# A change to a kernel

A Trainium2 kernel in raw Bass. Each change is traced through the code before it is run; then its result is given, and at the end why.

## The inputs

From the reference program:

~~~python
D_MODEL = 1024
BATCH = 1
SEQ = 256
DEPTH = 2
N_A_LAYERS = DEPTH // 2
N_B_LAYERS = DEPTH - N_A_LAYERS
A_HEADS = 4
A_QK_DIM = D_MODEL // 2 // A_HEADS
A_V_DIM = D_MODEL // A_HEADS
A_CHUNK = 64
GATE_SOFTCAP = 15.0
A_IN_DIM = 2 * A_HEADS * A_QK_DIM + 2 * A_HEADS * A_V_DIM + 2 * A_HEADS
B_GROUPS = ((128, 1), (512, 4), (2048, 16))
N_GROUPS = len(B_GROUPS)
B_HEAD_DIM = 64
B_HEADS = D_MODEL // B_HEAD_DIM
B_BLOCK = 128
REL_BUCKETS = 32
REL_MAX_DIST = 2048
D_FF = 2816
CONV_WIDTH = 3
EPS = 1e-6
kernel_name = "yoco_mlstm_dilated_attn_convffn"
_drawn_inputs = setup_inputs
def setup_inputs(seed: int = 0) -> dict:
    key = jax.random.key(seed)
    ks = jax.random.split(key, 20)
    f32 = jnp.float32
    nrm = lambda k, s, sc: jax.random.normal(k, s, f32) * sc
    att_w = N_GROUPS * B_HEADS * B_HEAD_DIM
    return {
        "x": nrm(ks[0], (BATCH, SEQ, D_MODEL), 1.0),
        "a_norm_g": 1.0 + nrm(ks[1], (N_A_LAYERS, D_MODEL), 0.02),
        "a_w_in": nrm(ks[2], (N_A_LAYERS, D_MODEL, A_IN_DIM), D_MODEL ** -0.5),
        "a_b_if": jnp.concatenate([nrm(ks[3], (N_A_LAYERS, A_HEADS), 0.1),
                                   3.0 + 3.0 * jax.random.uniform(ks[4], (N_A_LAYERS, A_HEADS), f32)], axis=-1),
        "a_hnorm_g": 1.0 + nrm(ks[5], (N_A_LAYERS, A_HEADS, A_V_DIM), 0.02),
        "a_w_out": nrm(ks[6], (N_A_LAYERS, A_HEADS * A_V_DIM, D_MODEL), (A_HEADS * A_V_DIM) ** -0.5),
        "kv_norm_g": 1.0 + nrm(ks[7], (D_MODEL,), 0.02),
        "w_kv": nrm(ks[8], (D_MODEL, 2 * att_w), D_MODEL ** -0.5),
        "b_norm_g": 1.0 + nrm(ks[9], (N_B_LAYERS, D_MODEL), 0.02),
        "b_w_q": nrm(ks[10], (N_B_LAYERS, D_MODEL, att_w), D_MODEL ** -0.5),
        "b_w_out": nrm(ks[11], (N_B_LAYERS, B_HEADS * B_HEAD_DIM, D_MODEL), (B_HEADS * B_HEAD_DIM) ** -0.5),
        "rel_bias": nrm(ks[12], (REL_BUCKETS, N_GROUPS * B_HEADS), 0.5),
        "f_norm_g": 1.0 + nrm(ks[13], (DEPTH, D_MODEL), 0.02),
        "f_w_up": nrm(ks[14], (DEPTH, D_MODEL, 2 * D_FF), D_MODEL ** -0.5),
        "f_conv_w": nrm(ks[15], (DEPTH, CONV_WIDTH, 2 * D_FF), CONV_WIDTH ** -0.5),
        "f_conv_b": nrm(ks[16], (DEPTH, 2 * D_FF), 0.01),
        "f_w_down": nrm(ks[17], (DEPTH, D_FF, D_MODEL), D_FF ** -0.5),
        "final_norm_g": 1.0 + nrm(ks[18], (D_MODEL,), 0.02),
    }
def setup_inputs(seed=0):
    import zlib
    import numpy as np
    out = dict(_drawn_inputs(seed))
    spreads = {}
    factors = {'a_hnorm_g': 4.619,
     'kv_norm_g': 8.0,
     'b_norm_g': 8.0,
     'f_norm_g': 2.861,
     'f_conv_b': 5.929,
     'final_norm_g': 2.901}
    for name, (base, spread) in spreads.items():
        noise = np.random.default_rng([zlib.crc32(name.encode()), seed]).standard_normal(out[name].shape)
        drawn = base * np.exp(spread * noise) if base else spread * noise
        out[name] = __import__('jax').numpy.asarray(drawn.astype(out[name].dtype))
    for name, factor in factors.items():
        out[name] = (out[name] * factor).astype(out[name].dtype)
    return out
~~~

## The kernel

This version passes the check below. Parts that the changes do not touch are left out, as marked.

~~~python
from contextlib import ExitStack
import concourse.bass as bass
import numpy as np
from concourse import mybir
P = 128
D = 1024
S = 256
KD = D // P
NT = S // P
CW = 256
SLOT = KD * CW
RING = 3
AH, DK, DV = 4, 128, 256
# ... lines 14 to 16 left out
NG, BH, DH = 3, 16, 64
HB = CW // DH
NHB = BH // HB
EPS = 1e-6
CAP = 15.0
BUCKETS, MAXD = 32, 2048
GROUPS = ((128, 1), (512, 4), (2048, 16))
DIST = 384
# ... lines 25 to 28 left out
U_QKV, U_BOUT = 50, 86
# ... lines 30 to 33 left out
T_QKV, T_BOUT = 42, 78
T_UP1, T_DOWN1 = 82, 104
E_UP0, E_QKV, E_UP1, E_END = 24, 68, 140, 184
# ... lines 37 to 40 left out
BODY = (("q", 1), ("k", 1), ("q", 2), ("k", 2), ("v", 0), ("v", 1), ("v", 2), ("q", 0), ("k", 0))
U_BODY = 52
# ... lines 43 to 58 left out
def build(nc, xT, vectors, b_if, a_w_in, a_w_out, w_kv, b_w_q, b_w_out, rel_bias, f_w_up,
          f_w_down, onehot, mask, group, out):
    ctx = ExitStack()
    with ctx:
        sems = {}
        def sem(name):
            sems[name] = ctx.enter_context(nc.semaphore(name))
            return sems[name]
        at = [(int(nc.sbuf_base) + 63) // 64 * 64]
        def place(name, shape, dt=F32, arena=None):
            cur = at if arena is None else arena
            n = 4
            for s in shape[1:]:
                n *= s
            t = nc.alloc_sbuf_tensor_at(name, shape, dt, offset=cur[0])
            cur[0] += (n + 63) // 64 * 64
            return t
        raw = [place(f"raw{s}", [P, SLOT]) for s in range(RING)]
        whi = [place(f"whi{s}", [P, KD, CW], F32R) for s in range(RING)]
        wlo = [place(f"wlo{s}", [P, KD, CW], F32R) for s in range(RING)]
        X = place("X", [P, KD, S])
# ... lines 80 to 102 stand in the diff
        hsq = place("hsq", [P, AH, 2, S], F32, ar)
        wg = place("wg", [P, KD, 2 * AH], F32, ar)
        wgh = place("wgh", [P, KD, 2 * AH], F32R, ar)
        wgl = place("wgl", [P, KD, 2 * AH], F32R, ar)
        gtm = place("gtm", [P, NT, 2 * AH], F32, ar)
        qT = place("qT", [P, AH, S], F32, ar)
        kT = place("kT", [P, AH, S], F32, ar)
        Vm = place("Vm", [P, NT, AH * DV], F32, ar)
# ... lines 111 to 115 left out
        gn = place("gn", [AH, S], F32, ar)
        gc = place("gc", [AH, S], F32, ar)
        gm = place("gm", [AH, S], F32, ar)
# ... lines 119 to 124 stand in the diff
        EB = place("EB", [P, AH, S], F32, ar)
        den = place("den", [P, AH, S], F32, ar)
        dinv = place("dinv", [P, AH, S], F32, ar)
        assert ar[0] <= nc.sbuf_usable_end, ar[0]
        hroot = place("hroot", [P, AH, S], F32, [base + 2 * 8192 + 4 * 256])
        hrs = place("hrs", [P, AH, S], F32, [base + 2 * 8192 + 4 * 256 + 4096])
        ar = [base]
        hs = place("hs", [P, KF, 2, S], F32R, ar)
        ub = place("ub", [P, 4, S + 2], F32, ar)
        cb = place("cb", [P, 4, S], F32, ar)
        gb = place("gb", [P, 2, S], F32, ar)
        hb_ = place("hb", [P, 2, S], F32, ar)
# ... lines 137 to 147 stand in the diff
        lsum = place("lsum", [P, 2 * HB], F32, ar)
        linv = place("linv", [P, 2 * HB], F32, ar)
        carry = place("carry", [P, 2], F32, ar)
        assert ar[0] <= nc.sbuf_usable_end, ar[0]
        ar = [base]
        Y = place("Y", [P, KD, S], F32, ar)
        assert at[0] <= nc.sbuf_usable_end
        bank = [ctx.enter_context(nc.psum_tensor(f"bank{b}", [P, 512], F32)) for b in range(3)]
        two = [ctx.enter_context(nc.psum_tensor(f"banks{b}", [P, 1024], F32)) for b in (34, 56)]
        bank += [two[0][:, 0:512], two[0][:, 512:1024], two[1][:, 0:512], two[1][:, 512:1024]]
        bank.append(ctx.enter_context(nc.psum_tensor("bank7", [P, 512], F32)))
        bvd = nc.dram_tensor("bias_by_distance", (NG * BH, DIST), F32, kind="Internal")
        raw_in = [sem(f"raw_in{s}") for s in range(RING)]
        hi_done = [sem(f"hi_done{s}") for s in range(RING)]
        lo_done = [sem(f"lo_done{s}") for s in range(RING)]
        w_used = [sem(f"w_used{s}") for s in range(RING)]
        x_in = [sem("x_in0"), sem("x_in1")]
        v_in, c_in, g_in = sem("v_in"), sem("c_in"), sem("g_in")
        bv_out, bi_in, y_out = sem("bv_out"), [sem(f"bi_in{h}") for h in range(HB)], sem("y_out")
        consts = sem("consts")
        bt_done, bt_copied = sem("bt_done"), sem("bt_copied")
        tile_done = sem("tile_done")
# ... lines 170 to 178 left out
        root_done, rstd_done = sem("root_done"), sem("rstd_done")
# ... lines 180 to 192 left out
        mhi_done, mlo_done = sem("mhi_done"), sem("mlo_done")
        pad_done = sem("pad_done")
        t1_done, cA_done, cB_done = sem("t1_done"), sem("cA_done"), sem("cB_done")
# ... lines 196 to 204 stand in the diff
            return n // RING + i * (step // RING) if step else n // RING
        def ge(eng, s, v):
            if not (isinstance(v, int) and v <= 0):
# ... lines 208 to 213 stand in the diff
        def _(sp):
            def load(n, i, step, src, nk):
                s = n % RING
                if n >= RING:
                    sp.wait_ge(lo_done[s], rnd(n, i, step))
                sp.dma_start(raw[s][:, 0:nk * CW].rearrange("p (k c) -> p k c", c=CW),
                             src).then_inc(raw_in[s], 16)
            def cols(w, c):
                return w.rearrange("(k p) n -> p k n", p=P)[:, :, bass.ds(c, CW)]
            w_in = a_w_in[0]
            for u in range(12):
                load(U_IN + u, 0, 0, cols(w_in, u * CW), KD)
                if u == 0:
                    for half in range(2):
                        ks = slice(4 * half, 4 * half + 4)
                        sp.dma_start(X[:, ks, :], xT[:, ks, :]).then_inc(x_in[half], 16)
            for u in range(4):
                load(U_AOUT + u, 0, 0, cols(a_w_out[0], u * CW), KD)
# ... lines 232 to 246 left out
            def block_unit(n, i, step, hb, kind, g):
                w = b_w_q[0] if kind == "q" else w_kv
                load(n, i, step, cols(w, hb * CW + (g + NG * (kind == "v")) * D), KD)
            block_unit(U_QKV, 0, 0, 0, "q", 0)
            block_unit(U_QKV + 1, 0, 0, 0, "k", 0)
            with sp.Fori(0, NHB - 1) as i:
                for j, (kind, g) in enumerate(BODY):
                    block_unit(U_BODY + j, i, 9, i + 1 if j >= 7 else i, kind, g)
            for j, (kind, g) in enumerate(BODY[:7]):
                block_unit(U_BODY + 27 + j, 0, 0, NHB - 1, kind, g)
            for u in range(4):
                load(U_BOUT + u, 0, 0, cols(b_w_out[0], u * CW), KD)
# ... lines 259 to 263 left out
            sp.wait_ge(y_out, 16 * 4)
            sp.wait_ge(bv_out, 16)
        @block.gpsimd
# ... lines 267 to 283 stand in the diff
                s = n % RING
                pool.wait_ge(hi_done[s], rnd(n, i, step) + 1)
                g.tensor_tensor(wlo[s][:, :, :], raw[s][:, :].rearrange("p (k c) -> p k c", c=CW),
                                whi[s][:, :, :].bitcast(F32), ALU.subtract).then_inc(lo_done[s], 1)
            for n in range(U_IN, 6):
                if n % RING:
                    lo(n)
            pool.wait_ge(dm_exp, 2 * AH)
            g.affine_select(out=EE[:, :, 0:S], in_=EE[:, :, 0:S], compare_op=ALU.is_ge, fill=0.0,
                            base=0, pattern=[[0, AH], [1, S]], channel_multiplier=-1)\
                .then_inc(dm_done, 1)
            g.affine_select(out=EE[:, :, S:384], in_=EE[:, :, S:384], compare_op=ALU.is_ge,
                            fill=0.0, base=0, pattern=[[0, AH], [1, P]], channel_multiplier=-1)\
                .then_inc(dm_done, 1)
            with pool.Fori(0, (U_END - 7) // RING) as i:
                for n in (7, 8):
                    lo(n, i, RING)
        @block.scalar
        def _(act):
            a = nc.scalar
            def hi(n, i=0, step=0):
                s = n % RING
                act.wait_ge(raw_in[s], (rnd(n, i, step) + 1) * 16)
                if n >= RING:
                    act.wait_ge(w_used[s], rnd(n, i, step))
                a.activation(whi[s][:, :, :], raw[s][:, :].rearrange("p (k c) -> p k c", c=CW),
                             ACT.Copy).then_inc(hi_done[s], 1)
            def post(k, q, sets, i=0, dq=0):
# ... lines 312 to 317 left out
                for dst, gain in sets:
                    a.activation(dst[:, bass.ds(k, 1), 0, :], X[:, bass.ds(k, 1), :], ACT.Copy,
                                 scale=vcols[:, bass.ds(k + gain, 1)]).then_inc(xhi_done, 1)
                a.activation(sq[:, q % 2, :], X[:, bass.ds(k, 1), :].rearrange("p a t -> p (a t)"),
                             ACT.Square).then_inc(sq_done, 1)
            def warm_root():
                a.activation(wroot[:, :], epsc[:, :], ACT.Sqrt).then_inc(warm, 1)
            def root_of(s, width, b):
# ... lines 326 to 332 stand in the diff
                a.activation(sig[:, k, :], sig[:, k, :], ACT.Sigmoid).then_inc(sig_done, 1)
            def m_hi(k):
                act.wait_ge(hg_done, k + 1)
                a.activation(xsB[:, k, 0, :], hm[:, k // 2, k % 2, :], ACT.Copy)\
                    .then_inc(mhi_done, 1)
            act.dma_start(vcols[:, :], vectors).then_inc(v_in, 16)
            act.dma_start(wg[:, :, :], a_w_in[0].rearrange("(k p) n -> p k n", p=P)
                          [:, :, 12 * CW:12 * CW + 2 * AH]).then_inc(g_in, 16)
            act.dma_start(bif[:, :], b_if).then_inc(g_in, 16)
            act.dma_start(oh[:], onehot).then_inc(c_in, 16)
# ... lines 343 to 349 stand in the diff
            for k in range(KD):
                post(k, k, ((xsA, V_A),))
            hi(1)
            root_of(0, S + NT, 7)
            hi(2)
            act.wait_ge(g_in, 32)
            a.activation(wgh[:, :, :], wg[:, :, :], ACT.Copy).then_inc(wgh_done, 1)
            for u in range(12):
                if u == 3:
                    act.wait_ge(gseq, 2)
                    a.activation(gt[:, :, :], gz[:, :, :], ACT.Tanh, scale=1.0 / CAP).then_inc(gact, 1)
                    act.wait_ge(gact, 1)
                    a.activation(gp[:, :], gt[:, 1, :], ACT.Exp, scale=-CAP).then_inc(gact, 1)
                    act.wait_ge(gact, 2)
                    a.activation(gl[:, :], gp[:, :], ACT.Ln, bias=onec[0:AH, 0:1])\
                        .then_inc(gact, 1)
                    act.wait_ge(bt_copied, 1)
                    act.dma_start(bvd.ap(), bv[:, :]).then_inc(bv_out, 16)
                    act.wait_ge(gseq, 6)
                    a.activation(gx[:, :], gd[:, :], ACT.Exp).then_inc(gates_done, 1)
                if u == 5:
                    for b in range(2):
                        act.wait_ge(eb_done, b + 1)
                        a.activation(EB[:, 2 * b:2 * b + 2, :],
                                     bank[(3, 7)[b]][:, :].rearrange("p (h t) -> p h t", h=2),
                                     ACT.Copy).then_inc(eb_copied, 1)
# ... lines 376 to 381 left out
                for h in {7: (0, 1), 8: (2,), 9: (3,)}.get(u, ()):
                    act.wait_ge(den_done, h + 1)
                    a.activation(den[:, h, :], bank[7][:, 0:S], ACT.Abs).then_inc(den_abs, 1)
# ... lines 385 to 410 left out
            def ffn(layer, u_up, e_up, u_down, q0, sets, s):
                f0, p0 = 4 * PAIRS * layer, PAIRS * layer
                def first_tap(p, g):
                    for c in range(2):
# ... lines 415 to 418 left out
                        a.activation(cb[:, j, :], ub[:, j, 2:S + 2], ACT.Identity,
                                     scale=conv_col(layer, 2, ch), bias=conv_col(layer, 3, ch))\
# ... lines 421 to 443 left out
                with act.Fori(0, 3) as i:
                    hi(u_down + 3, i, 3)
                    hi(u_down + 4, i, 3)
                    for c in range(2):
                        post(i * 2 + c, q0 + c, sets, i, 2)
                    hi(u_down + 5, i, 3)
                for n in (12, 13):
                    if u_down + n < U_END:
                        hi(u_down + n)
# ... lines 453 to 455 left out
                if u_down + 14 < U_END:
                    hi(u_down + 14)
            ffn(0, U_UP0, E_UP0, U_DOWN0, 16, ((xsA, V_KV), (xsB, V_B)), 1)
# ... lines 459 to 469 stand in the diff
                    act.wait_ge(nmx_done, hb * 8 + (s + 1))
# ... lines 471 to 498 stand in the diff
            for u in range(4):
                if u == 3:
                    warm_root()
# ... lines 502 to 504 left out
                hi(U_BOUT + u + 3)
            ffn(1, U_UP1, E_UP1, U_DOWN1, 32, (), 3)
            root_of(4, S, 6)
        @block.vector
        def _(dve):
            v = nc.vector
            def lo(n, i=0, step=0):
                if n % RING or n >= U_END:
                    return
                dve.wait_ge(hi_done[0], rnd(n, i, step) + 1)
                v.tensor_tensor(wlo[0][:, :, :], raw[0][:, :].rearrange("p (k c) -> p k c", c=CW),
                                whi[0][:, :, :].bitcast(F32), ALU.subtract).then_inc(lo_done[0], 1)
# ... lines 517 to 521 left out
            def post(k, q, x0, sets, i=0, dq=0):
                for m, (dst, gain) in enumerate(sets):
                    dve.wait_ge(xhi_done, x0 + m + 1 + i * (dq * len(sets)))
                    v.scalar_tensor_tensor(dst[:, bass.ds(k, 1), 1, :], X[:, bass.ds(k, 1), :],
                                           vcols[:, bass.ds(k + gain, 1)],
                                           dst[:, bass.ds(k, 1), 0, :].bitcast(F32),
                                           ALU.mult, ALU.subtract).then_inc(xlo_done, 1)
# ... lines 529 to 532 left out
            def gated(k):
# ... lines 534 to 536 left out
                v.scalar_tensor_tensor(hk, hk, col(V_HN + k), sig[:, k, :], ALU.mult, ALU.mult)\
                    .then_inc(hg_done, 1)
            def m_lo(k):
                dve.wait_ge(mhi_done, k + 1)
                v.tensor_tensor(xsB[:, k, 1, :], hm[:, k // 2, k % 2, :],
# ... lines 542 to 548 stand in the diff
                    dve.wait_ge(w_used[n % RING], rnd(n, i, step) + 1)
                else:
                    dve.wait_ge(tile_done, m + 1)
            def residual(k, c, m, n, b, i=0, step=0):
                complete(c, m, n, i, step)
                xk = X[:, bass.ds(k, 1), :].rearrange("p a t -> p (a t)")
                v.tensor_tensor(xk, xk, bank[b][:, 0:S], ALU.add).then_inc(x_new, 1)
# ... lines 556 to 561 left out
            rstd_of(0, S + NT)
            dve.wait_ge(wgh_done, 1)
            v.tensor_tensor(wgl[:, :, :], wg[:, :, :], wgh[:, :, :].bitcast(F32), ALU.subtract)\
                .then_inc(wgl_done, 1)
            for u in range(12):
# ... lines 567 to 573 left out
                if u == 3:
                    dve.wait_ge(bt_done, 1)
                    v.tensor_copy(bv[:, :], bank[6][0:NG * BH, 0:DIST]).then_inc(bt_copied, 1)
# ... lines 577 to 590 left out
                    v.tensor_tensor(gd[:, :], gn[:, :], gm[:, :], ALU.subtract).then_inc(gseq, 1)
                if u == 5:
                    dve.wait_ge(ct_done, 1)
                    v.tensor_copy(cS[:, :, :].rearrange("p s h -> p (s h)"),
                                  bank[4][:, 0:NT * AH]).then_inc(cs_done, 1)
                    dve.wait_ge(cs_done, 1)
                    for h in range(AH):
                        dve.wait_ge(mb_done, 2 * (h // 2) + 2)
                        m = bank[5 + h // 2][:, (h % 2) * S:(h % 2 + 1) * S]
                        v.tensor_scalar(EE[:, h, 0:S], m, cS[:, 0, h:h + 1], 0.0,
                                        ALU.subtract, ALU.max).then_inc(ee_done, 1)
                        v.tensor_scalar(EE[:, h, S:384], m[:, P:S], cS[:, 1, h:h + 1], 0.0,
                                        ALU.subtract, ALU.max).then_inc(ee_done, 1)
# ... lines 604 to 610 left out
                for h in {7: (0, 1), 8: (2,), 9: (3,)}.get(u, ()):
# ... lines 612 to 615 left out
                    v.reciprocal(dinv[:, h, :], den[:, h, :]).then_inc(dinv_done, 1)
# ... lines 617 to 635 left out
                for c in range(2):
                    t = 2 * u + c
                    complete(c, T_IN + u, U_IN + u)
                    ps = bank[t % 3][:, 0:S]
# ... lines 640 to 654 left out
            def outproj(u0, t0, q0, x0, sets):
                acc_clear(q0)
                for u in range(4):
                    lo(u0 + u + 2)
                    for c in range(2):
                        residual(2 * u + c, c, t0 + u, u0 + u, c)
                    for c in range(2):
                        dve.wait_ge(x_new, q0 + 2 * u + c + 1 - KD)
                        post(2 * u + c, q0 + 2 * u + c, x0 + 2 * u + c, sets)
            outproj(U_AOUT, T_AOUT, 8, 8, ((xsA, V_F0),))
            def ffn(layer, u_up, t_up, u_down, t_down, q0, x0, sets, s):
# ... lines 666 to 673 left out
                def taps(p, g):
                    for c in range(2):
                        j = 2 * g + c
                        dve.wait_ge(t1_done, 4 * p + (f0 + j + 1))
                        v.scalar_tensor_tensor(cb[:, j, :], ub[:, j, 1:S + 1],
                                               conv_col(layer, 1, p * 2 + (KF * g + c)),
                                               cb[:, j, :], ALU.mult, ALU.add).then_inc(cA_done, 1)
                    for c in range(2):
                        j = 2 * g + c
                        dve.wait_ge(cA_done, 4 * p + (f0 + j + 1))
                        v.scalar_tensor_tensor(cb[:, j, :], ub[:, j, 0:S],
                                               conv_col(layer, 0, p * 2 + (KF * g + c)),
                                               cb[:, j, :], ALU.mult, ALU.add).then_inc(cB_done, 1)
# ... lines 687 to 720 left out
                def column(i, n, ii, step, last):
# ... lines 722 to 724 left out
                    m = 6 if last else 0
                    for c in range(2):
                        residual(i * 2 + c, c, i + t_down, n + 2, 4 + c, ii, step)
                    for c in range(2):
                        dve.wait_ge(x_new, q0 + m + c + 1 - KD + ii * (0 if last else 2))
                        post(i * 2 + c, q0 + m + c, x0 + (m + c) * len(sets), sets, ii,
                             0 if last else 2)
# ... lines 732 to 737 stand in the diff
                hb = NHB - 1 if last else i
                def evac(j, c):
                    read_qkv(n0 + j, i, step, hb * 9 + (2 + j), 2 + j, c, *BODY[j])
                def biased(s):
                    h, tt = divmod(s, 2)
                    w = P * (1 + tt)
                    dve.wait_ge(sc_done, hb * 8 + (s + 1))
                    if tt == 0:
                        dve.wait_ge(bi_in[h], hb * 16 + 16)
# ... lines 747 to 753 stand in the diff
                        scale=1.0, scalar=-3e38, op0=ALU.add, op1=ALU.max,
                        accum_out=mxx[:, s:s + 1]).then_inc(smax_done, 1)
# ... lines 756 to 783 stand in the diff
                    evac(j, 0)
                    evac(j, 1)
                biased(0)
# ... lines 787 to 814 stand in the diff
                if kind == "q":
                    o = v.scalar_tensor_tensor(
                        QT[:, g, c, :].rearrange("p (a t) -> p a t", a=NT)[:, :, ::-1],
                        ps.rearrange("p (a t) -> p a t", a=NT), DH ** -0.5,
                        rstd[:, 0:S].rearrange("p (a t) -> p a t", a=NT), ALU.mult, ALU.mult)
# ... lines 820 to 826 stand in the diff
            for u in range(2):
                if u:
                    lo(U_QKV + u + 2)
# ... lines 830 to 834 left out
            outproj(U_BOUT, T_BOUT, 24, 32, ((xsB, V_F1),))
            ffn(1, U_UP1, T_UP1, U_DOWN1, T_DOWN1, 32, 40, (), 3)
            rstd_of(4, S)
            for k in range(KD):
                v.scalar_tensor_tensor(Y[:, k, :], X[:, k, :], col(V_FIN + k), rstd[:, 0:S],
                                       ALU.mult, ALU.mult).then_inc(yn_done, 1)
        @block.tensor
        def _(pe):
            t_ = nc.tensor
            def three(ps, hi_w, lo_w, hi_x, lo_x, first, last):
                t_.matmul(ps, hi_w, hi_x, start=first, stop=False)
                t_.matmul(ps, hi_w, lo_x, start=False, stop=False)
                return t_.matmul(ps, lo_w, hi_x, start=False, stop=last)
            def unit(n, xs, banks, i=0, step=0, ks=(0, KD), ktot=KD, wait_bank=(), k_wait=None,
                     token_major=False):
                s = n % RING
                pe.wait_ge(lo_done[s], rnd(n, i, step) + 1)
# ... lines 852 to 854 left out
                for k, c in order:
# ... lines 856 to 859 left out
                    cs = slice(c * P, (c + 1) * P)
                    first, last = k == 0, k == ktot - 1
                    kk = k - k0
                    if token_major:
                        ps = bank[banks[c]][:, 0:CW]
                        t_.matmul(ps, xs[:, k, 0, cs], whi[s][:, kk, :], start=first, stop=False)
                        t_.matmul(ps, xs[:, k, 0, cs], wlo[s][:, kk, :], start=False, stop=False)
                        mm = t_.matmul(ps, xs[:, k, 1, cs], whi[s][:, kk, :], start=False,
                                       stop=last)
                    else:
                        mm = three(bank[banks[c]][:, 0:S], whi[s][:, kk, cs], wlo[s][:, kk, cs],
                                   xs[:, k, 0, :], xs[:, k, 1, :], first, last)
                    if (k, c) == order[-1]:
                        mm.then_inc(w_used[s], 1)
                    elif last:
                        mm.then_inc(tile_done, 1)
            def sums(s, b, tokens):
                pe.wait_ge(acc_done, 8 * (s + 1))
                mm = t_.matmul(bank[b][:, 0:S], ones[:], acc[:, :], start=True, stop=True)
                if tokens:
                    for tt in range(NT):
# ... lines 881 to 887 stand in the diff
                unit(U_IN + u, xsA, [t % 3, (t + 1) % 3], wait_bank=waits,
                     k_wait=(lambda k: pe.wait_ge(xlo_done, k + 1)) if u == 0 else None,
                     token_major=4 <= u < 8)
                if u == 0:
                    sums(0, 7, True)
                if u == 1:
                    pe.wait_ge(wgl_done, 1)
                    for tt in range(NT):
                        ps = bank[3][:, tt * 2 * AH:(tt + 1) * 2 * AH]
                        ts_ = slice(tt * P, (tt + 1) * P)
                        for k in range(KD):
                            t_.matmul(ps, xsA[:, k, 0, ts_], wgh[:, k, :], start=k == 0, stop=False)
                            t_.matmul(ps, xsA[:, k, 0, ts_], wgl[:, k, :], start=False, stop=False)
                            mm = t_.matmul(ps, xsA[:, k, 1, ts_], wgh[:, k, :], start=False,
                                           stop=k == KD - 1)
                    mm.then_inc(gates_ps, 1)
                if u == 2:
                    pe.wait_ge(c_in, 64)
                    t_.matmul(bank[6][0:NG * BH, 0:DIST], rb[:, :], oh[:, :], start=True,
                              stop=False)
                    t_.matmul(bank[6][0:NG * BH, 0:DIST], gs[:, :], mk[:, :], start=False,
                              stop=True).then_inc(bt_done, 1)
                    pe.wait_ge(gtm_done, 2)
                    for j in range(2):
                        for tt in range(NT):
                            mm = t_.transpose(bank[4][0:AH, j * S + tt * P:j * S + (tt + 1) * P],
                                              gtm[:, tt, j * AH:(j + 1) * AH], ident[:])
                    mm.then_inc(gtt_done, 1)
                if u == 4:
                    pe.wait_ge(gates_done, 1)
                    for st in range(NT):
                        mm = t_.transpose(bank[4][:, st * AH:(st + 1) * AH],
                                          gc[:, st * P:(st + 1) * P], ident[0:AH, 0:AH])
                    mm.then_inc(ct_done, 1)
# ... lines 922 to 924 left out
                    for h in range(AH):
                        mm = t_.matmul(bank[(3, 7)[h // 2]][:, (h % 2) * S:(h % 2 + 1) * S],
                                       sel[:, h, :], gx[:, :], start=True, stop=True)
                        if h % 2:
                            mm.then_inc(eb_done, 1)
# ... lines 930 to 938 left out
                for h in {6: (0, 1), 7: (2,), 8: (3,)}.get(u, ()):
# ... lines 940 to 946 left out
                    for c in range(2):
                        cs = slice(h * DV + c * P, h * DV + (c + 1) * P)
                        t_.matmul(b[:, c * S:(c + 1) * S], Vm[:, 0, cs], SD[:, h, 0:S],
                                  start=True, stop=False)
                        mm = t_.matmul(b[:, c * S + P:(c + 1) * S], Vm[:, 1, cs],
                                       SD[:, h, S:384], start=False, stop=True)
                    mm.then_inc(num_done, 1)
                if u in (7, 9):
                    for h in (0, 1) if u == 7 else (2, 3):
                        pe.wait_ge(hsq_done, h + 1)
                        ps = bank[3 + h // 2][:, (h % 2) * S:(h % 2 + 1) * S]
                        t_.matmul(ps, ones[:], hsq[:, h, 0, :], start=True, stop=False)
                        mm = t_.matmul(ps, ones[:], hsq[:, h, 1, :], start=False, stop=True)
                        if h % 2:
                            mm.then_inc(hss_done, 1)
            def outproj(u0, e0, xs, k_wait, q0):
                pe.wait_ge(ev_done, e0)
                for u in range(4):
                    unit(u0 + u, xs, [0, 1],
                         wait_bank=[(x_new, q0 - KD + 2 * u + c - 1) for c in range(2)] if u else (),
                         k_wait=None if u else k_wait)
# ... lines 968 to 990 left out
            outproj(U_AOUT, E_UP0, xsB, lambda k: pe.wait_ge(mlo_done, k + 1), 8)
            ffn(U_UP0, E_UP0, U_DOWN0, 0, xsA, 8, 16, 1)
            def tile_of(n, i, step, ev, u, c, kind, k_wait=None):
                s = n % RING
                if c == 0:
                    pe.wait_ge(lo_done[s], rnd(n, i, step) + 1)
                pe.wait_ge(ev_done, ev + (c - 2))
                ps = bank[(2 * u + c) % 3][:, 0:CW]
                cs = slice(c * P, (c + 1) * P)
                xs = xsB if kind == "q" else xsA
                for k in range(KD):
                    if k_wait and c == 0:
                        k_wait(k)
                    first, last = k == 0, k == KD - 1
                    if kind == "v":
                        t_.matmul(ps, xs[:, k, 0, cs], whi[s][:, k, :], start=first, stop=False)
                        t_.matmul(ps, xs[:, k, 0, cs], wlo[s][:, k, :], start=False, stop=False)
                        mm = t_.matmul(ps, xs[:, k, 1, cs], whi[s][:, k, :], start=False, stop=last)
                    else:
                        mm = three(ps, whi[s][:, k, cs], wlo[s][:, k, cs], xs[:, k, 0, :],
                                   xs[:, k, 1, :], first, last)
                mm.then_inc(w_used[s] if c else tile_done, 1)
            def block(i, step, last):
                n0 = U_BODY + (27 if last else 0)
                hb = NHB - 1 if last else i
                def tile(j, c):
                    tile_of(n0 + j, i, step, hb * 18 + (E_QKV + 2 * (2 + j)), 2 + j, c, BODY[j][0])
                def scores(s):
                    h, tt = divmod(s, 2)
                    rows = slice((h % 2) * DH, (h % 2 + 1) * DH)
                    w = P * (1 + tt)
                    if s == 0:
                        pe.wait_ge(ev_done, hb * 18 + (E_QKV + 12))
                    else:
                        pe.wait_ge(smax_done, hb * 8 + s)
                    for g in range(NG):
                        mm = t_.matmul(two[0][:, g * w:(g + 1) * w],
                                       QT[rows, g, h // 2, tt * P:(tt + 1) * P],
                                       KT[rows, g, h // 2, 0:w], start=True, stop=True)
# ... lines 1030 to 1066 stand in the diff
                scores(0)
                for m in range(6):
                    tile(4 + m // 2, m % 2)
                    scores(m + 1)
                    turned(m)
                if not last:
# ... lines 1073 to 1075 left out
                if not last:
                    tile(7, 1)
                mixed(0)
                mixed(1)
                turned(7)
                if not last:
# ... lines 1082 to 1091 stand in the diff
                            (lambda k: pe.wait_ge(xlo_done, 16 + 2 * k + 2)) if u == 0 else None)
                if u == 0:
                    sums(2, 7, True)
# ... lines 1095 to 1101 stand in the diff
    def cols(a):
        return np.asarray(a).reshape(-1, P).T
    g = {n: np.asarray(a) for n, a in inputs.items()}
    vectors = [g["a_norm_g"], g["kv_norm_g"], g["b_norm_g"], g["f_norm_g"][0], g["f_norm_g"][1],
# ... lines 1106 to 1128 left out
~~~

## The check

Each version is built for the chip and then run in the instruction-level simulator with its race detector on. The run must end, and the outputs must be finite and agree with the reference within bounds. A version can fail by a data race, a semaphore race, a deadlock, NaN or inf, wrong values, a read of memory that it has not written, or a refusal by the build. The simulator fills memory that was never written with NaN and refuses most reads of bytes that still belong to an earlier tile.

## Change 1, to the kernel above

~~~diff
--- before.py
+++ after.py
@@ -80,23 +80,15 @@
         xsA = place("xsA", [P, KD, 2, S], F32R)
         xsB = place("xsB", [P, KD, 2, S], F32R)
         ident = place("ident", [P, P])
-        anti = place("anti", [P, P])
         ones = place("ones", [P, P])
-        sel = place("sel", [AH, AH, P])
         vcols = place("vcols", [P, V_END])
         acc = place("acc", [P, S])
         sq = place("sq", [P, 2, S])
-        root = place("root", [P, S + NT])
         rstd = place("rstd", [P, S + NT])
         bif = place("bif", [AH, 2])
         epsc = place("epsc", [P, 1])
         onec = place("onec", [P, 1])
         wroot = place("wroot", [P, 1])
-        bv = place("bv", [NG * BH, DIST])
-        oh = place("oh", [BUCKETS, DIST])
-        mk = place("mk", [NG, DIST])
-        gs = place("gs", [NG, NG * BH])
-        rb = place("rb", [BUCKETS, NG * BH])
         base = at[0]
         ar = [base]
         hm = place("hm", [P, AH, 2, S], F32, ar)
@@ -119,6 +111,12 @@
         gd = place("gd", [AH, S], F32, ar)
         gx = place("gx", [AH, S], F32, ar)
         gones = place("gones", [AH, S], F32, ar)
+        sel = place("sel", [AH, AH, P], F32, ar)
+        bv = place("bv", [NG * BH, DIST], F32, ar)
+        oh = place("oh", [BUCKETS, DIST], F32, ar)
+        mk = place("mk", [NG, DIST], F32, ar)
+        gs = place("gs", [NG, NG * BH], F32, ar)
+        rb = place("rb", [BUCKETS, NG * BH], F32, ar)
         cS = place("cS", [P, NT, AH], F32, ar)
         EE = place("EE", [P, AH, 384], F32, ar)
         SD = place("SD", [P, AH, 384], F32, ar)
@@ -137,11 +135,12 @@
         ar = [base]
         QT = place("QT", [P, NG, 2, S], F32, ar)
         KT = place("KT", [P, NG, 2, S], F32, ar)
-        Va = place("Va", [P, NT, NG, CW], F32, ar)
-        PT = place("PT", [P, HB, 9, P], F32, ar)
-        Bi = place("Bi", [P, HB, NG, S], F32, ar)
+        Vh = place("Vh", [P, NT, NG, CW], F32R, ar)
+        Vl = place("Vl", [P, NT, NG, CW], F32R, ar)
+        PTh = place("PTh", [P, HB, NG, 3, P], F32R, ar)
+        PTl = place("PTl", [P, HB, NG, 3, P], F32R, ar)
+        Bi = place("Bi", [P, 2, NG, S], F32, ar)
         SB = place("SB", [P, 2, NG * S], F32, ar)
-        ohb = place("ohb", [P, NT, CW], F32, ar)
         aTs = place("aTs", [P, KD, 2, S], F32R, ar)
         nmx = place("nmx", [P, 2 * HB], F32, ar)
         mxx = place("mxx", [P, 2 * HB], F32, ar)
@@ -196,9 +195,10 @@
         silu_done, mul_done = sem("silu_done"), sem("mul_done")
         hhi_done, hlo_done = sem("hhi_done"), sem("hlo_done")
         sc_done, smax_done, nmx_done = sem("sc_done"), sem("smax_done"), sem("nmx_done")
-        exp_done, tr_done, pt_done = sem("exp_done"), sem("tr_done"), sem("pt_done")
-        pv_done, linv_done, o_done = sem("pv_done"), sem("linv_done"), sem("o_done")
-        flip_done, ahi_done, alo_done = sem("flip_done"), sem("ahi_done"), sem("alo_done")
+        exp_done, linv_done, p_done = sem("exp_done"), sem("linv_done"), sem("p_done")
+        tr_done, pthi_done, ptlo_done = sem("tr_done"), sem("pthi_done"), sem("ptlo_done")
+        vhi_done, pv_done = sem("vhi_done"), sem("pv_done")
+        ahi_done, alo_done = sem("ahi_done"), sem("alo_done")
         yn_done = sem("yn_done")
         block = ctx.enter_context(nc.Block())
         def rnd(n, i=0, step=0):
@@ -208,6 +208,16 @@
                 eng.wait_ge(s, v)
         def col(c):
             return vcols[:, c:c + 1]
+        def head_out(hb, h, part):
+            rows = slice((h % 2) * DH, (h % 2 + 1) * DH)
+            dst = aTs[rows, bass.ds(hb * 2 + h // 2, 1), part, :]\
+                .rearrange("p a (b t) -> p (a b) t", b=NT)
+            src = bank[(7, 4)[h // 2]][rows, (h % 2) * S:(h % 2 + 1) * S]\
+                .rearrange("p (b t) -> p b t", b=NT)[:, :, ::-1]
+            return dst, src
+        def n_v(n):
+            last, j = divmod(n - U_BODY, 27)
+            return last * 18 + 2 * (j - 4)
         def conv_col(layer, tap, ch):
             return vcols[:, bass.ds(ch + (V_CONV + (4 * layer + tap) * 2 * KF), 1)]
         @block.sync
@@ -267,17 +277,14 @@
         def _(pool):
             g = nc.gpsimd
             g.memset(ident[:], 0.0).then_inc(consts, 1)
-            g.memset(anti[:], 0.0).then_inc(consts, 1)
             g.memset(sel[:], 0.0).then_inc(consts, 1)
             g.memset(ones[:], 1.0).then_inc(consts, 1)
             g.memset(epsc[:], EPS).then_inc(consts, 1)
             g.memset(onec[:], 1.0).then_inc(consts, 1)
             g.memset(gones[:], 1.0).then_inc(consts, 1)
-            pool.wait_ge(consts, 7)
+            pool.wait_ge(consts, 6)
             g.affine_select(out=ident[:], in_=ident[:], compare_op=ALU.not_equal, fill=1.0, base=0,
                             pattern=[[-1, P]], channel_multiplier=1).then_inc(consts, 1)
-            g.affine_select(out=anti[:], in_=anti[:], compare_op=ALU.not_equal, fill=1.0,
-                            base=-(P - 1), pattern=[[1, P]], channel_multiplier=1).then_inc(consts, 1)
             g.affine_select(out=sel[:], in_=sel[:], compare_op=ALU.not_equal, fill=1.0, base=0,
                             pattern=[[-1, AH], [0, P]], channel_multiplier=1).then_inc(consts, 1)
             def lo(n, i=0, step=0):
@@ -326,7 +333,7 @@
                 act.wait_ge(ss_done, s + 1)
                 if s:
                     act.wait_ge(rstd_done, s)
-                a.activation(root[:, 0:width], bank[b][:, 0:width], ACT.Sqrt, bias=epsc[:, 0:1],
+                a.activation(rstd[:, 0:width], bank[b][:, 0:width], ACT.Sqrt, bias=epsc[:, 0:1],
                              scale=1.0 / D).then_inc(root_done, 1)
             def gate(k):
                 act.wait_ge(ev_done, 16 + k + 1)
@@ -343,7 +350,7 @@
             act.dma_start(mk[:], mask).then_inc(c_in, 16)
             act.dma_start(gs[:], group).then_inc(c_in, 16)
             act.dma_start(rb[:], rel_bias).then_inc(c_in, 16)
-            act.wait_ge(consts, 10)
+            act.wait_ge(consts, 8)
             warm_root()
             hi(0)
             act.wait_ge(v_in, 16)
@@ -459,11 +466,9 @@
             def block(i, step, last):
                 n0 = U_BODY + (27 if last else 0)
                 hb = NHB - 1 if last else i
-                for h in range(HB):
-                    if h == 0:
-                        act.wait_ge(bv_out, 16)
+                def load_bias(h):
                     src = bass.AP(bvd, (hb * HB + h) * DIST, [[1, P], [BH * DIST, NG], [1, S]])
-                    act.dma_start(Bi[:, h, :, :], src).then_inc(bi_in[h], 16)
+                    act.dma_start(Bi[:, h % 2, :, :], src).then_inc(bi_in[h], 16)
                 def soft(s):
                     h, tt = divmod(s, 2)
                     w = NG * P * (1 + tt)
@@ -471,28 +476,52 @@
                     a.activation(SB[:, s % 2, 0:w], SB[:, s % 2, 0:w], ACT.Exp,
                                  bias=nmx[:, s:s + 1], accum_out=lsum[:, s:s + 1])\
                         .then_inc(exp_done, 1)
-                def a_hi(c):
-                    act.wait_ge(flip_done, hb * 2 + (c + 1))
-                    a.activation(aTs[:, bass.ds(hb * 2 + c, 1), 0, :], bank[3][:, 0:S]
-                                 .rearrange("p (a t) -> p a t", a=1), ACT.Copy)\
-                        .then_inc(ahi_done, 1)
+                def v_hi(j, c):
+                    if c:
+                        act.wait_ge(w_used[(n0 + j) % RING], rnd(n0 + j, i, step) + 1)
+                    else:
+                        act.wait_ge(tile_done, hb * 9 + (T_QKV + 2 + j + 1))
+                    a.activation(Vh[:, c, BODY[j][1], :], bank[(2 * (2 + j) + c) % 3][:, 0:S],
+                                 ACT.Copy, scale=rstd[:, S + c:S + c + 1]).then_inc(vhi_done, 1)
+                def p_hi(s):
+                    h, tt = divmod(s, 2)
+                    act.wait_ge(tr_done, hb * 8 + (s + 1))
+                    a.activation(PTh[:, h, :, tt:2 * tt + 1, :],
+                                 two[1][:, 0:NG * (1 + tt) * P]
+                                 .rearrange("p (g b q) -> p g b q", g=NG, b=1 + tt), ACT.Copy)\
+                        .then_inc(pthi_done, 1)
+                def a_hi(h):
+                    act.wait_ge(pv_done, hb * HB + (h // 2 * 2 + 2))
+                    a.activation(*head_out(hb, h, 0), ACT.Copy).then_inc(ahi_done, 1)
+                act.wait_ge(bv_out, 16)
+                load_bias(0)
+                load_bias(1)
                 for j in range(4):
                     hi(n0 + j + 3, i, step)
-                for m in range(3):
-                    soft(2 * m)
-                    soft(2 * m + 1)
-                    hi(n0 + 4 + m + 3, i, step)
-                soft(6)
+                soft(0)
+                for m in range(6):
+                    v_hi(4 + m // 2, m % 2)
+                    soft(m + 1)
+                    if m in (0, 2):
+                        load_bias(m // 2 + 2)
+                    p_hi(m)
+                    if m % 2:
+                        hi(n0 + 4 + m // 2 + 3, i, step)
                 soft(7)
+                p_hi(6)
                 if not last:
                     hi(n0 + 7 + 3, i, step)
+                p_hi(7)
                 a_hi(0)
+                a_hi(1)
                 if not last:
                     hi(n0 + 8 + 3, i, step)
-                a_hi(1)
+                a_hi(2)
+                a_hi(3)
             hi(U_QKV + 3)
             root_of(2, S + NT, 7)
             hi(U_QKV + 4)
+            act.wait_ge(rstd_done, 3)
             with act.Fori(0, NHB - 1) as i:
                 block(i, 9, False)
             block(0, 0, True)
@@ -542,7 +571,7 @@
                                 xsB[:, k, 0, :].bitcast(F32), ALU.subtract).then_inc(mlo_done, 1)
             def rstd_of(s, width):
                 dve.wait_ge(root_done, s + 1)
-                v.reciprocal(rstd[:, 0:width], root[:, 0:width]).then_inc(rstd_done, 1)
+                v.reciprocal(rstd[:, 0:width], rstd[:, 0:width]).then_inc(rstd_done, 1)
                 dve.wait_ge(rstd_done, s + 1)
             def complete(c, m, n, i=0, step=0):
                 if c:
@@ -732,6 +761,7 @@
                 with dve.Fori(0, 3) as i:
                     column(i, u_down, i, 3, False)
                 column(3, u_down + 9, 0, 0, True)
+            dve.wait_ge(bv_out, 16)
             ffn(0, U_UP0, T_UP0, U_DOWN0, T_DOWN0, 16, 16, ((xsA, V_KV), (xsB, V_B)), 1)
             def block(i, step, last):
                 n0 = U_BODY + (27 if last else 0)
@@ -747,7 +777,7 @@
                     if s >= 2:
                         dve.wait_ge(tr_done, hb * 8 + (s - 1))
                     v.memset(carry[:, s % 2:s % 2 + 1], 0.0)
-                    bb = Bi[:, h, :, :] if tt else Bi[:, h, :, P:S]
+                    bb = Bi[:, h % 2, :, :] if tt else Bi[:, h % 2, :, P:S]
                     v.tensor_tensor_reduce(
                         out=SB[:, s % 2, 0:NG * w].rearrange("p (g f) -> p g f", g=NG),
                         in0=two[0][:, 0:NG * w].rearrange("p (g f) -> p g f", g=NG), in1=bb,
@@ -756,28 +786,25 @@
                     dve.wait_ge(smax_done, hb * 8 + (s + 1))
                     v.tensor_scalar(nmx[:, s:s + 1], mxx[:, s:s + 1], -1.0, None, ALU.mult)\
                         .then_inc(nmx_done, 1)
-                def pt_copy(s):
+                def normed(s):
+                    w = NG * P * (1 + s % 2)
+                    dve.wait_ge(exp_done, hb * 8 + (s + 1))
+                    v.reciprocal(linv[:, s:s + 1], lsum[:, s:s + 1]).then_inc(linv_done, 1)
+                    dve.wait_ge(linv_done, hb * 8 + (s + 1))
+                    v.tensor_scalar(SB[:, s % 2, 0:w], SB[:, s % 2, 0:w], linv[:, s:s + 1], None,
+                                    ALU.mult).then_inc(p_done, 1)
+                def p_lo(s):
                     h, tt = divmod(s, 2)
-                    w = NG * (1 + tt)
-                    dve.wait_ge(tr_done, hb * 8 + (s + 1))
-                    v.tensor_copy(PT[:, h, 3 * tt:3 * tt + w, :].rearrange("p b q -> p (b q)"),
-                                  two[1][:, 0:w * P]).then_inc(pt_done, 1)
-                def normed(h):
-                    dve.wait_ge(exp_done, hb * 8 + (2 * h + 2))
-                    v.reciprocal(linv[:, 2 * h:2 * h + 2], lsum[:, 2 * h:2 * h + 2])\
-                        .then_inc(linv_done, 1)
-                    dve.wait_ge(linv_done, hb * HB + (h + 1))
-                    dve.wait_ge(pv_done, hb * HB + (h + 1))
-                    for tt in range(NT):
-                        v.tensor_scalar(ohb[:, tt, h * DH:(h + 1) * DH],
-                                        bank[(7, 4)[h % 2]][:, tt * DH:(tt + 1) * DH],
-                                        linv[:, 2 * h + tt:2 * h + tt + 1], None, ALU.mult)\
-                            .then_inc(o_done, 1)
-                def a_lo(c):
-                    dve.wait_ge(ahi_done, hb * 2 + (c + 1))
-                    v.tensor_tensor(aTs[:, bass.ds(hb * 2 + c, 1), 1, :],
-                                    bank[3][:, 0:S].rearrange("p (a t) -> p a t", a=1),
-                                    aTs[:, bass.ds(hb * 2 + c, 1), 0, :].bitcast(F32), ALU.subtract)\
+                    dve.wait_ge(pthi_done, hb * 8 + (s + 1))
+                    v.tensor_tensor(PTl[:, h, :, tt:2 * tt + 1, :],
+                                    two[1][:, 0:NG * (1 + tt) * P]
+                                    .rearrange("p (g b q) -> p g b q", g=NG, b=1 + tt),
+                                    PTh[:, h, :, tt:2 * tt + 1, :].bitcast(F32), ALU.subtract)\
+                        .then_inc(ptlo_done, 1)
+                def a_lo(h):
+                    dve.wait_ge(ahi_done, hb * HB + (h + 1))
+                    dst, src = head_out(hb, h, 1)
+                    v.tensor_tensor(dst, src, head_out(hb, h, 0)[0].bitcast(F32), ALU.subtract)\
                         .then_inc(alo_done, 1)
                 for j in range(4):
                     lo(n0 + j + 2, i, step)
@@ -787,28 +814,31 @@
                 for m in range(6):
                     if m % 2 == 0:
                         lo(n0 + 4 + m // 2 + 2, i, step)
+                    normed(m)
                     evac(4 + m // 2, m % 2)
                     biased(m + 1)
-                    pt_copy(m)
+                    p_lo(m)
                 if not last:
                     lo(n0 + 7 + 2, i, step)
+                normed(6)
                 biased(7)
-                pt_copy(6)
+                p_lo(6)
                 if not last:
                     evac(7, 0)
+                normed(7)
+                if not last:
                     evac(7, 1)
-                normed(0)
-                normed(1)
-                pt_copy(7)
+                p_lo(7)
                 if not last:
                     lo(n0 + 8 + 2, i, step)
+                a_lo(0)
+                a_lo(1)
+                if not last:
                     evac(8, 0)
-                normed(2)
-                normed(3)
-                a_lo(0)
+                a_lo(2)
+                a_lo(3)
                 if not last:
                     evac(8, 1)
-                a_lo(1)
             def read_qkv(n, i, step, m, u, c, kind, g):
                 complete(c, m + T_QKV, n, i, step)
                 ps = bank[(2 * u + c) % 3][:, 0:S]
@@ -820,7 +850,9 @@
                 elif kind == "k":
                     o = v.tensor_tensor(KT[:, g, c, :], ps, rstd[:, 0:S], ALU.mult)
                 else:
-                    o = v.tensor_scalar(Va[:, c, g, :], ps, rstd[:, S + c:S + c + 1], None, ALU.mult)
+                    dve.wait_ge(vhi_done, (n_v(n) + c + 1) + (i * 6 if step else 0))
+                    o = v.scalar_tensor_tensor(Vl[:, c, g, :], ps, rstd[:, S + c:S + c + 1],
+                                               Vh[:, c, g, :].bitcast(F32), ALU.mult, ALU.subtract)
                 o.then_inc(ev_done, 1)
             lo(U_QKV + 2)
             rstd_of(2, S + NT)
@@ -881,7 +913,7 @@
                         mm = t_.matmul(bank[b][:, S + tt:S + tt + 1], acc[:, tt * P:(tt + 1) * P],
                                        ones[:, 0:1], start=True, stop=True)
                 mm.then_inc(ss_done, 1)
-            pe.wait_ge(consts, 10)
+            pe.wait_ge(consts, 8)
             for u in range(12):
                 t = 2 * u
                 waits = [(ev_done, t + c - 2) for c in range(2)]
@@ -1030,37 +1062,29 @@
                     mm.then_inc(sc_done, 1)
                 def turned(s):
                     tt = s % 2
-                    pe.wait_ge(exp_done, hb * 8 + (s + 1))
+                    pe.wait_ge(p_done, hb * 8 + (s + 1))
                     if s:
-                        pe.wait_ge(pt_done, hb * 8 + s)
+                        pe.wait_ge(ptlo_done, hb * 8 + s)
                     for b in range(NG * (1 + tt)):
                         mm = t_.transpose(two[1][:, b * P:(b + 1) * P],
                                           SB[:, s % 2, b * P:(b + 1) * P], ident[:])
                     mm.then_inc(tr_done, 1)
                 def mixed(h):
-                    pe.wait_ge(pt_done, hb * 8 + (2 * h + 2))
+                    pe.wait_ge(ptlo_done, hb * 8 + (2 * h + 2))
                     if h == 0:
                         pe.wait_ge(ev_done, hb * 18 + (E_QKV + 18))
-                    elif h == 1:
+                    elif h == 2:
                         pe.wait_ge(smax_done, hb * 8 + 8)
-                    else:
-                        pe.wait_ge(o_done, hb * 8 + (2 * h - 2))
-                    for tt in range(NT):
-                        blocks = [(g, 0, g) for g in range(NG)] if tt == 0 else \
-                            [(g, kt, 3 + 2 * g + kt) for g in range(NG) for kt in range(NT)]
-                        for m, (g, kt, b) in enumerate(blocks):
-                            mm = t_.matmul(bank[(7, 4)[h % 2]][:, tt * DH:(tt + 1) * DH],
-                                           PT[:, h, b, :], Va[:, kt, g, h * DH:(h + 1) * DH],
-                                           start=m == 0, stop=m == len(blocks) - 1)
+                    b, o = bank[(7, 4)[h // 2]], (h % 2) * S
+                    cs = slice(h // 2 * P, (h // 2 + 1) * P)
+                    for g in range(NG):
+                        for kt in range(NT):
+                            ps = b[:, o + kt * P:o + S]
+                            ph, pl = (x[:, h, g, 2 * kt:2 + kt, :].rearrange("p b q -> p (b q)")
+                                      for x in (PTh, PTl))
+                            mm = three(ps, Vh[:, kt, g, cs], Vl[:, kt, g, cs], ph, pl,
+                                       g == kt == 0, g == NG - 1 and kt == 1)
                     mm.then_inc(pv_done, 1)
-                def flipped(c):
-                    pe.wait_ge(o_done, hb * 8 + (4 * c + 4))
-                    if c:
-                        pe.wait_ge(alo_done, hb * 2 + 1)
-                    for tt in range(NT):
-                        mm = t_.matmul(bank[3][:, tt * P:(tt + 1) * P],
-                                       ohb[:, tt, c * P:(c + 1) * P], anti[:], start=True, stop=True)
-                    mm.then_inc(flip_done, 1)
                 for j in range(4):
                     tile(j, 0)
                     tile(j, 1)
@@ -1082,10 +1106,8 @@
                     tile(8, 0)
                 mixed(2)
                 mixed(3)
-                flipped(0)
                 if not last:
                     tile(8, 1)
-                flipped(1)
             for u in range(2):
                 for c in range(2):
                     tile_of(U_QKV + u, 0, 0, E_QKV + 2 * u, u, c, "qk"[u],
@@ -1095,7 +1117,7 @@
             with pe.Fori(0, NHB - 1) as i:
                 block(i, 9, False)
             block(0, 0, True)
-            outproj(U_BOUT, E_UP1, aTs, lambda k: pe.wait_ge(alo_done, k + 1), 24)
+            outproj(U_BOUT, E_UP1, aTs, lambda k: pe.wait_ge(alo_done, 2 * k + 2), 24)
             ffn(U_UP1, E_UP1, U_DOWN1, PAIRS, xsB, 32, 32, 3)
             sums(4, 6, False)
 def laid_out(inputs):
~~~

### Trace

1. Hunks in order.
- Persistent SBUF: `anti`, `root` removed; `sel`, `bv`, `oh`, `mk`, `gs`, `rb` move into the first arena.
- Attention arena: `Va`, `PT`, `ohb` replaced by `Vh`, `Vl`, `PTh`, `PTl` (F32R); `Bi` shrinks to two slots.
- Semaphores: `p_done`, `pthi_done`, `ptlo_done`, `vhi_done` new; `pt_done`, `o_done`, `flip_done` gone.
- Helpers `head_out` (banks 7, 4; `aTs` half rows) and `n_v`.
- GpSimd: `consts` 7 to 6; later waits 10 to 8.
- `root_of` and `rstd_of` work in place on `rstd`.
- ScalarE block: `load_bias`, `v_hi`, `p_hi`, `a_hi`, wait `rstd_done` 3.
- VectorE: wait `bv_out`; `normed`, `p_lo`, `a_lo`; `Vl` in `read_qkv`.
- TensorE: `turned`, `mixed` rewritten, `flipped` removed, `outproj` waits `alo_done` 2k+2.

2. `consts`: six memsets and two selects give 6, then 8. The counts agree.

3. `rstd` in place. `root_of` waits `rstd_done` ≥ s, which covers the reciprocal only. Are the readers of the previous `rstd` finished when Sqrt overwrites it? `root_of` also waits `ss_done`; `sums` waits `acc_done`, which follows new `X`, which follows the projection that consumed those evacuations. For s=2 the down projection precedes it, for s=4 likewise. The `acc_done` lines and `root_of(1)`, `root_of(3)` are left out. ScalarE's new read of `rstd[:, S + c]` in `v_hi` is covered by `act.wait_ge(rstd_done, 3)`.

4. Moved tables now overlay `hs`/`ub`/`cb`. `bv` is read by the DMA to `bvd`; `dve.wait_ge(bv_out, 16)` precedes VectorE's ffn, and ScalarE's ffn writes wait on chains that are left out. `oh`, `mk`, `gs`, `rb` are read before `bt_done`, and `sel` before `eb_done`, both far earlier in the wait chain.

5. Space. Freed: 512 + 2048 + 1088 + 1536·3 + 192·2 = 8640 bytes. Attention arena before: 6144·2 + 6144 + 18432 + 12288 + 6144 + 2048 + 16384 + 256 = 73984. After: 12288 + 12288 + 36864 + 6144 + 6144 + 16384 + 256 = 90368. Persistent after: 73728 + 8192 + 32768 + 1024 + 1024 + 2048 + 1088 + 256 = 120128 plus `vcols` (8 taps × 44 columns plus gains, about 1.6 KiB). Sum 210496 plus `vcols`, about 212200, against 208 KiB = 212992, which the Trainium skill, "SBUF — State Buffer", gives as approximate. `V_END` is left out; the printed numbers fit. The first arena grows by 7040, less than the 8640 freed.

6. Counts in block 0 and later. `n_v`: n = 56, 57, 58 gives 0, 2, 4; plus c+1 plus 6i gives 1..6, 7..12, 13..18; last block n = 83: divmod(31, 27) = (1, 4), 18, so 19..24. Six `vhi_done` per block agree. `v_hi` c=0 waits `hb*9 + T_QKV + 3 + j`; VectorE's `complete` waits m+1 with m = `hb*9 + 2 + j + T_QKV`, the same. `pv_done`, `ahi_done`, `alo_done` count 4 per block; chunk k = 2hb + h//2 needs 4hb+2 or 4hb+4 = 2k+2. Agreed.

7. PSUM sharing. `v_hi` (ScalarE) reads a tile bank, then VectorE waits `vhi_done`, then TensorE waits `ev_done`. `two[1]`: `tr_done` → `p_hi` → `pthi_done` → `p_lo` → `ptlo_done` → next `turned`. One engine at a time.

8. Deadlock? m=0: `soft(0)` → `normed(0)`; `tile(4,0)` → `v_hi` → `evac(4,0)` → `biased(1)` needs `scores(1)`, issued after `tile(4,0)` and needing `smax_done` 1 → `soft(1)`; `turned(0)` needs `p_done` 1 → `p_hi(0)` → `p_lo(0)`. m=5 has the same shape. `soft(6)` is issued at m=5, `normed(6)`, `biased(7)` need `tr_done` 6 from `turned(5)`. `turned(6)` and `scores(7)` stand in left-out lines. `turned(7)` needs `normed(7)`, after `evac(7,0)`, whose tile precedes. No cycle in the printed lines.

9. `mixed`. kt=0 reads slots 0:2 and writes 256 columns; kt=1 reads slot 2 and writes columns o+128..o+256. `p_hi` tt=0 fills slot 0, tt=1 fills 1:3. All are written, and waits `ptlo_done` 2h+2 cover them. Head 1's `start` clears the bits of bank 7, not the data, as the Trainium skill, "PSUM — Partial Sum Buffer", states; head 0's group is complete by then. `Vh`, `Vl`: `ev_done` `E_QKV + 18` covers `evac(6,1)`. Bank 4 is half of `two[0]`: `mixed(2)` waits `smax_done` 8hb+8.

10. Banks 7 and 4 on reading. `a_hi(0)` waits `pv_done` 4hb+2, so TensorE has left bank 7. `a_hi(0)` and `a_hi(1)` touch partitions 0-63 and 64-127; `a_lo(0)` waits `ahi_done` 1 and may run beside `a_hi(1)`, in different quadrants of one bank, which the PSUM page measures as clean. Next block's `scores(0)` writes `two[0][:, 0:384]`, bank 3 only, after `ev_done` from VectorE evacs that follow `a_lo(3)` in VectorE's queue; the next `mixed(0)` waits `ptlo_done` likewise later. `alo_done` itself is not awaited there, but several waited VectorE operations lie between.

11. `Bi` reuse inside a block. `load_bias(2)` at m=0 overwrites slot 0, read by `biased(0)`, `biased(1)`. It follows `soft(1)`'s `act.wait_ge(nmx_done, hb*8+2)`, and `nmx` follows `dve.wait_ge(smax_done, ...)`. The wait stands before the DMA in ScalarE's stream. `load_bias(3)` at m=2 follows the wait for `nmx_done` 4, covering `biased(3)`. Closed. At block start, slots 0, 1 were last read by `biased(5)`, `biased(7)`, covered by `soft(7)`'s wait. `bi_in[h]` rises 16 per block per head.

12. First block overlay. Offsets: `QT` 0, `KT` 6144, `Vh` 12288, `Vl` 18432, `PTh` 24576, `PTl` 43008, `Bi` 61440..67584. `hs` is 22·2·256·4 = 45056, `ub` to 49216, `cb` to 53312, `gb` to 55360, `hb` to 57408. `Bi` lies above all of them, and above-range data belongs to the long-finished first arena. `Vh`, `PTh` overlay `hs`, written only after tiles that TensorE runs after the down projection.

13. `PTh` and `Vh` rewrite in the next block: `p_hi(0)` waits `tr_done`, `v_hi` waits `tile_done`, both from TensorE instructions after `mixed(3)`; matmuls complete in program order per the Trainium skill, "TensorE: Matmul & The Clock Gate". `SB`: `normed(s)` waits `exp_done`, `turned` waits `p_done`, `biased(s+2)` waits `tr_done`. `linv`/`lsum` column s: `soft(s)` of the next block follows `nmx_done` later than `normed(s)`.

14. Values and operands. Queries are reversed within each 128-block in `QT`; `head_out` undoes it with `::-1`. Rows (h%2)·64 of `cs` select head h's features. `a_lo`: PSUM input and SBUF input both start at partition 64, one SBUF input only. ScalarE reading PSUM with step −1: the Trainium skill does not say. `p_lo` uses three free dims with one PSUM input. Rounded hi/lo with the lo·lo term dropped gives small error.

15. Weighing. No printed line shows a certain fault. Open points: the SBUF margin under 1 KiB with `V_END` unseen, and the reversed ScalarE read. The riskiest new access is `load_bias(2)` over slot 0, closed by `act.wait_ge(nmx_done, hb * 8 + (s + 1))` in `soft(1)`; next is `a_lo(0)` beside `a_hi(1)` in bank 7, separated by quadrant only, which could be reported as a conflict. The forecast is a pass.

Verdict before the run: it passes the check (chance of passing: 57 in 100).

### Result

The version passed the check.

## Why change 1 passed

A near version failed with a data race:

~~~text
PsumBankConflict: PSUM bank conflict (core 0): Activation READ(banks34) and the earlier PE WRITE(banks34) both use PSUM bank 4, partitions 0-31, and nothing orders them: the earlier instruction is PE instruction #4719 and engine Activation is only synchronized with PE instructions through #4701.
Prior Instruction I-6890 :  PE Matmult out=[dt.float32@banks34_set+896:[[1024, 128], [1, 128]]] in=[dt.float32r@PTh_114_set+4480:[[4608, 128], [1, 128]], dt.float32r@Vl_113_set+1408:[[1536, 128], [1, 128]]] start_tensor_calc=False stop_tensor_calc=True tile_size=(128, 128) tile_position=(0, 0)  update:S[pv_done]++1
[cut]
~~~

From that version to this one:

~~~diff
--- before.py
+++ after.py
@@ -492,5 +492,5 @@
                         .then_inc(pthi_done, 1)
                 def a_hi(h):
-                    act.wait_ge(pv_done, hb * HB + (h + 1))
+                    act.wait_ge(pv_done, hb * HB + (h // 2 * 2 + 2))
                     a.activation(*head_out(hb, h, 0), ACT.Copy).then_inc(ahi_done, 1)
                 act.wait_ge(bv_out, 16)
~~~

The easiest break is ScalarE reading a head's output while TensorE still writes the neighbouring head. `mixed` puts heads 2 and 3 into one bank, `bank[(7, 4)[h // 2]]`, at columns `(h % 2) * S`, on all 128 partitions. The deciding rule comes from the PSUM page named in step 9: two engines in one bank and quadrant collide even at disjoint columns. The line that holds is `act.wait_ge(pv_done, hb * HB + (h // 2 * 2 + 2))`, which waits for both heads.

The near version waited `h + 1`. The write in the message, I-6890, is the last matmul of `mixed(3)`:
- Output offset 896 = 512 + 256 + 128.
- `PTh` offset 4480 = 3·1152 + 2·384 + 2·128.
- `Vl` offset 1408 = 768 + 512 + 128.
- #4719 − #4701 = 18, the 3·2·3 matmuls of one `mixed`.

The reader is `a_hi(2)`: ScalarE is synchronized only through #4701, the end of `mixed(2)`, and `a_hi(2)` reads partitions 0-63 of bank 4, while `a_hi(3)` reads 64-127 and waits for `mixed(3)`.

Bank 7 escaped because `a_hi(0)` follows `p_hi(7)`, whose `tr_done` wait needs `turned(7)`, issued after `mixed(1)`. By that page, the near version on a chip could read wrong data and end with status 1004 (not run).

The trace in hindsight. The forecast was right. Step 10 cited the deciding wait only for `a_hi(0)`, where `p_hi(7)` already orders bank 7. It never checked `a_hi(2)` (4hb+4, bank 4), and step 15 ranked other accesses riskier.

Step 5 omits `carry` (64 bytes): "73984" is 74048, "90368" is 90432, "210496" is 210560. Step 14, "both start at partition 64": true for odd heads; even heads start at 0.

Steps 3, 4, 5, 8 and 12 rested on left-out lines or constants (`acc_done`, `V_END`, `turned(6)`, `KF`). Step 4's "overlay `hs`/`ub`/`cb`" is not shown by the printed lines: if lines 111 to 115 hold `sig`, `gz`, `gt`, `gp` and `gl` at the sizes their uses imply (14336 bytes), `sel` starts at offset 54080 and `bv` at 56128, over `gb` and `hb` instead. The pass shows that SBUF fits, and that build and simulator accept the reversed ScalarE read and `a_lo(0)` beside `a_hi(1)`; the chip was not run.

To carry over. When a change packs two heads' matmul outputs into column halves of one PSUM bank, check for each bank that the reader's wait counts the last matmul group writing that bank and quadrant, not only the group whose columns it reads.
